# A change to a kernel

A Trainium2 kernel in Tile for eight cores. Each change is traced through the code before it is run; then its result is given, and at the end why.

## The inputs

From the reference program:

~~~python
D_MODEL = 1024
BATCH = 1
SEQ = 2048
DEPTH = 2
CTX_LEN = 256
GRID_W = 64
INNER = D_MODEL
HEAD_DIM = 64
A_WIDTH = INNER // 2
B_WIDTH = INNER - A_WIDTH
B_HEADS = B_WIDTH // HEAD_DIM
B_KV_HEADS = B_HEADS // 4
KV_WIDTH = B_KV_HEADS * HEAD_DIM
CONV_WIDTH = 31
Q_BLOCK = 128
ROPE_THETA = 10000.0
C_WIDTH = INNER // 2
C_GROUPS = 4
C_GROUP_DIM = C_WIDTH // C_GROUPS
D_WIDTH = INNER - C_WIDTH
D_HEADS = D_WIDTH // HEAD_DIM
NA_ROWS = 8
NA_COLS = 16
EPS = 1e-6
NEG_INF = -1e30
N_AB = (DEPTH + 1) // 2
N_CD = DEPTH // 2
AB_Q_OFF = 2 * A_WIDTH
AB_K_OFF = AB_Q_OFF + B_WIDTH
AB_V_OFF = AB_K_OFF + KV_WIDTH
AB_Z_OFF = AB_V_OFF + KV_WIDTH
AB_IN = AB_Z_OFF + INNER
CD_Q_OFF = C_WIDTH
CD_K_OFF = CD_Q_OFF + D_WIDTH
CD_V_OFF = CD_K_OFF + D_WIDTH
CD_Z_OFF = CD_V_OFF + D_WIDTH
CD_IN = CD_Z_OFF + INNER
kernel_name = "hybrid_prefix_dit_conv_gqa_fnet_natten"
_drawn_inputs = setup_float32
def setup_float32(seed: int = 0) -> dict:
    key = jax.random.key(0)
    ks = iter(jax.random.split(key, 32))
    nrm = lambda shape, s: jax.random.normal(next(ks), shape, jnp.float32) * s
    gain = lambda shape: 1.0 + nrm(shape, 0.05)
    return {
        "x": nrm((BATCH, SEQ, D_MODEL), 1.0),
        "c": nrm((BATCH, D_MODEL), 1.0),
        "ctx": nrm((BATCH, CTX_LEN, D_MODEL), 1.0),
        "c_ctx": nrm((D_MODEL,), 1.0),
        "ab_w_ada": nrm((N_AB, D_MODEL, 3 * D_MODEL), 0.5 * D_MODEL ** -0.5),
        "ab_b_ada": nrm((N_AB, 3 * D_MODEL), 0.01),
        "ab_norm_g": gain((N_AB, D_MODEL)),
        "ab_w_in": nrm((N_AB, D_MODEL, AB_IN), D_MODEL ** -0.5),
        "ab_conv_w": nrm((N_AB, CONV_WIDTH, A_WIDTH), CONV_WIDTH ** -0.5),
        "ab_conv_b": nrm((N_AB, A_WIDTH), 0.01),
        "ab_ln_g": gain((N_AB, A_WIDTH)),
        "ab_ln_b": nrm((N_AB, A_WIDTH), 0.01),
        "ab_q_norm_g": gain((N_AB, HEAD_DIM)),
        "ab_k_norm_g": gain((N_AB, HEAD_DIM)),
        "ab_w_out": nrm((N_AB, INNER, D_MODEL), INNER ** -0.5),
        "cd_w_ada": nrm((N_CD, D_MODEL, 3 * D_MODEL), 0.5 * D_MODEL ** -0.5),
        "cd_b_ada": nrm((N_CD, 3 * D_MODEL), 0.01),
        "cd_norm_g": gain((N_CD, D_MODEL)),
        "cd_w_in": nrm((N_CD, D_MODEL, CD_IN), D_MODEL ** -0.5),
        "cd_w_fourier": nrm((N_CD, C_GROUPS, C_GROUP_DIM, C_GROUP_DIM), C_GROUP_DIM ** -0.5),
        "cd_rpb": nrm((N_CD, D_HEADS, 2 * NA_ROWS - 1, 2 * NA_COLS - 1), 0.1),
        "cd_w_out": nrm((N_CD, INNER, D_MODEL), INNER ** -0.5),
        "final_norm_g": gain((D_MODEL,)),
    }
def setup_float32(seed=0):
    import zlib
    import numpy as np
    out = dict(_drawn_inputs(seed))
    spreads = {}
    factors = {'ctx': 4.538,
     'ab_b_ada': 8.0,
     'ab_norm_g': 8.0,
     'ab_conv_b': 8.0,
     'ab_ln_g': 8.0,
     'ab_ln_b': 8.0,
     'ab_q_norm_g': 8.0,
     'ab_k_norm_g': 8.0,
     'cd_b_ada': 8.0,
     'cd_norm_g': 7.412,
     'cd_rpb': 8.0}
    for name, (base, spread) in spreads.items():
        noise = np.random.default_rng([zlib.crc32(name.encode()), seed]).standard_normal(out[name].shape)
        drawn = base * np.exp(spread * noise) if base else spread * noise
        out[name] = __import__('jax').numpy.asarray(drawn.astype(out[name].dtype))
    for name, factor in factors.items():
        out[name] = (out[name] * factor).astype(out[name].dtype)
    return out
def setup_inputs():
    return {k: jnp.asarray(v).astype(jnp.bfloat16) for k, v in setup_float32(0).items()}
~~~

## The kernel

This version passes the check below. Parts that the changes do not touch are left out, as marked.

~~~python
from itertools import chain
import numpy as np
import ml_dtypes
import concourse.bass as bass
from concourse import mybir
from concourse.libnrt import PhysicalAddress, get_dma_mask_from_physical, logical_to_physical_core_id
F32 = mybir.dt.float32
F32R = mybir.dt.float32r
BF = mybir.dt.bfloat16
F16 = mybir.dt.float16
OP = mybir.AluOpType
AF = mybir.ActivationFunctionType
AX = mybir.AxisListType
ALL = ("core_a", "core_b", "hbm")
GROUPS = [list(range(8))]
ARMS = 512
def _route(arm, rank):
    first = arm.logical - arm.logical % 8
    dst = logical_to_physical_core_id(first + rank, arm.node_id_4, trn_type="TRN2")
    pa = PhysicalAddress.from_phys(dst, node_id=arm.node_id_4)
    return pa, get_dma_mask_from_physical(arm.pa.phys, dst)
def _halo_arrivals(arm, rank):
    first = arm.logical - arm.logical % 8
    phys = [logical_to_physical_core_id(first + r, arm.node_id_4, trn_type="TRN2") for r in range(8)]
    total = 0
    for src in ((rank - 1) % 8, rank, (rank + 1) % 8):
        mask = 0xFFFF
        for dst in ((src - 1) % 8, (src + 1) % 8):
            mask &= get_dma_mask_from_physical(phys[src], phys[dst])
        total += bin(mask).count("1")
    return total
def _arrivals(arm, senders, rank):
    first = arm.logical - arm.logical % 8
    phys = [logical_to_physical_core_id(first + r, arm.node_id_4, trn_type="TRN2") for r in range(8)]
    return sum(bin(get_dma_mask_from_physical(phys[r], phys[rank])).count("1") for r in senders)
def input_shard_spec():
    return {
        "ab_w_ada": (None, None, ALL),
        "ab_b_ada": (None, ALL),
        "cd_w_ada": (None, None, ALL),
        "cd_b_ada": (None, ALL),
    }
def _tables():
    d = np.arange(128) % 64
    i = d // 2
    inv = 10000.0 ** (-np.arange(16, dtype=np.float64) / 16.0)
    rope = np.zeros((8, 128, 2, 288), np.float32)
    for p in range(8):
        t = 256 * p + np.arange(256)
        row, col = t // 64, t % 64
        ang = np.where((i < 16)[:, None], row[None, :] * inv[i % 16][:, None], col[None, :] * inv[i % 16][:, None])
        sgn = np.where(d % 2 == 0, -1.0, 1.0)[:, None]
        rope[p, :, 0, :256] = np.cos(ang)
        rope[p, :, 1, :256] = np.sin(ang) * sgn
        rope[p, :, 0, 256:] = 1.0
    mask = np.full((8, 2, 128, 12, 40), -1e30, np.float32)
    for p in range(8):
        for b in range(2):
            for r in range(4):
                for c in range(32):
                    qr, qc = 4 * p + r, 32 * b + c
                    rs = min(max(qr - 4, 0), 24)
                    cs = min(max(qc - 8, 0), 48)
                    for kr in range(12):
                        ka = 4 * p - 4 + kr
                        if rs <= ka < rs + 8:
                            lo, hi = cs - 24 * b, cs + 16 - 24 * b
                            mask[p, b, 32 * r + 31 - c, kr, lo:hi] = 0.0
    mask = mask.reshape(8, 2, 128, 3, 4, 40).swapaxes(3, 4)
    l = np.arange(2048)
    ang = 2 * np.pi * ((l[:, None] * l[None, :]) % 2048) / 2048.0
    cs = np.stack([np.cos(ang), np.sin(ang)], 1)[:1024] / 32.0
    cs = cs.reshape(8, 128, 2, 8, 4, 2, 16, 2)
    cs = cs.transpose(3, 1, 7, 0, 2, 5, 4, 6)
    cs = np.ascontiguousarray(cs.reshape(8, 128, 16, 256)).astype(np.float16)
    c = np.arange(128)
    a = 2 * np.pi * ((c[:, None] * c[None, :]) % 128) / 128.0
    cdft = np.concatenate([np.cos(a), np.sin(a)], 1).astype(np.float16)
    ident = np.eye(128, dtype=np.float32)
    rev = np.zeros((128, 128), np.float32)
    for r in range(4):
        for k in range(32):
            rev[32 * r + 31 - k, 32 * r + k] = 1.0
    blk = np.zeros((128, 128), np.float32)
    blk[:64, :64] = blk[64:, 64:] = 1.0 / 64.0
    delta = np.eye(8, dtype=np.float32)
    sel = np.zeros((128, 32), np.float32)
    for t in range(4):
        sel[32 * t:32 * t + 32] = 0.5 * np.eye(32)
    flags = np.ones((8, 128, 4), np.float32)
    flags[0, :, 0] = flags[0, :, 2] = 0.0
    flags[7, :, 1] = flags[7, :, 3] = 0.0
    bf = ml_dtypes.bfloat16
    return dict(
        rope=rope, mask=mask.reshape(8, 2, 128, 480).astype(bf), dft=cs, cdft=cdft,
        ident=ident.astype(bf), rev=rev.astype(bf), blk=blk, delta=delta, flags=flags, sel=sel.astype(bf),
        zpad=np.zeros((1, 128), bf),
    )
def kernel(tc, ins, outs):
    nc = tc.nc
    out = outs[0]
    T = {k: nc.inline_tensor(v, name="tb_" + k) for k, v in _tables().items()}
    pid = nc.sync.partition_id()
    order = {"on": False, "act": False}
    class Queue:
        def __init__(self, eng, key):
            self.eng, self.key = eng, key
        def __getattr__(self, name):
            call = getattr(self.eng, name)
            def run(*a, **k):
                ins = call(*a, **k)
                return tc.keep_in_program_order(ins) if order[self.key] else ins
            return run
    V, A, PE = nc.vector, Queue(nc.scalar, "act"), Queue(nc.tensor, "on")
    G, S = nc.gpsimd, nc.sync
    mm = PE.matmul
    from contextlib import ExitStack
    rp = nc.dram_tensor("rp_scratch", [3848], BF)
    def after(first, second):
        tc.add_manual_dep(first.ins, second.ins.name, mybir.DependencyInfo(mybir.DependencyClass.NoSync, mybir.DependencyReason.DATA), reason="order")
    def hold(first, second):
        for one in second if isinstance(second, list) else [second]:
            tc.add_manual_dep(first.ins, one.ins.name, mybir.DependencyInfo(mybir.DependencyClass.Sync, mybir.DependencyReason.DATA), reason="order")
    def rsq(o, i, scale=1.0, behind=None):
        pre = None
        if behind is not None:
            with tc.issue_after(behind.ins):
                pre = A.preload_act_table_set("natural_log_exp_and_others")
        ln = A.activation(o, i, AF.Ln, bias=epst[0:i.shape[0], 0:1], scale=scale)
        if pre is not None:
            after(ln, pre)
        A.activation(o, o, AF.Exp, scale=-0.5)
    def gather(pairs, ns=None):
        with tc.collective(replica_groups=GROUPS, shared_outs=[s for *_, s in pairs], sems=1) as cc:
            (recv,) = cc.sems
            inc = 0
            for o, i, pat, s in pairs:
                inc += cc.remote_dma_broadcast_einops(o, i, remote_sem=recv, repeat=pat)
            cc.wait_inc(recv, inc, acquire=[s for *_, s in pairs], expected_ns=ns)
    def weave(main, *sides):
        sides = [[g, n, n] for g, n in sides]
        for i, _ in enumerate(main):
            for sd in sides:
                sd[2] -= 1
                while sd[2] <= 0:
                    sd[2] += sd[1]
                    if next(sd[0], StopIteration) is StopIteration:
                        sd[2] = 10 ** 9
        for sd in sides:
            for _ in sd[0]:
                pass
    def late_start(gen, n):
        for _ in range(n):
            yield
        yield from gen
    with ExitStack() as es:
# ... lines 157 to 160 left out
        epst = cp.tile([128, 1], F32, name="epst")
        V.memset(epst[:], 1e-6)
        win = wp.tile([128, 8, 3072], BF, name="win", tag="win")
        wout = wp.tile([128, 8, 1024], BF, name="wout", tag="wout")
        P32 = cp.tile([128, 64], F32, name="P32")
        P32b = cp.tile([128, 64], F32, name="P32b")
        MC = cp.tile([128, 4, 2, 128], F16, name="MC")
        C32 = cp.tile([128, 16], F32, name="C32")
        ADA = pp_.tile([128, 2, 2, 24], F32, name="ADA")
        x1T = pp_.tile([128, 8, 288], F32, name="x1T")
        r1 = pp_.tile([128, 288], F32, name="r1")
        w1 = e1.enter_context(tc.sbuf_pool(name="w1", bufs=1))
        cpar = cp.tile([16, 128], BF, name="cpar")
        params = cp.tile([64, 128], BF, name="params")
        cw = w1.tile([128, 4, 32], BF, name="cw")
        V.memset(params[:], 0.0)
        V.memset(cw[:], 0.0)
        def rows(eng, dst, r0, src, n):
            eng.dma_start(out=dst[r0:r0 + n, :], in_=src.rearrange("(n c) -> n c", c=128))
# ... lines 180 to 182 left out
        ident = cp.tile([128, 128], BF, name="ident")
        S.dma_start(out=ident[:], in_=T["ident"][:])
        wada = [w1.tile([128, 8, 384], BF, name=f"wada{L}", tag="wada", bufs=1) for L in range(1)]
        S.dma_start(out=wada[0][:], in_=ins["ab_w_ada"][0].rearrange("(k p) n -> p k n", p=128))
        rows(A, params, 16, ins["ab_norm_g"][0], 8)
        rows(A, params, 40, ins["ab_b_ada"][0], 3)
        for r, nm in ((58, "ab_q_norm_g"), (59, "ab_k_norm_g")):
            A.dma_start(out=params[r:r + 1, :].rearrange("p (a d) -> p a d", a=2), in_=bass.AP(ins[nm][0:1].tensor, 0, [[64, 1], [0, 2], [1, 64]]))
        params2 = cp.tile([64, 128], BF, name="params2")
        V.memset(params2[:], 0.0)
# ... lines 193 to 200 left out
        xt = [cp.tile([128, 1024], BF, name=f"xt{i}") for i in range(3)]
# ... lines 202 to 212 left out
        rope = w1.tile([128, 2, 288], F32, name="rope")
        S.dma_start(out=rope[:], in_=T["rope"][bass.ds(pid, 1)].rearrange("o p a t -> (o p) a t"))
        blk32 = w1.tile([128, 128], F32, name="blk32")
        S.dma_start(out=blk32[:], in_=T["blk"][:])
        blk = w1.tile([128, 128], F32R, name="blk")
        V.tensor_copy(blk[:], blk32[:])
        S.dma_start(out=win[:, :, 1024:1536], in_=w_in[:, :, 1024:1536])
        for t in range(4):
            n = 8 if t < 3 else 7
            S.dma_start(out=cw[0:16 * n, t, :], in_=bass.AP(ins["ab_conv_w"][0:1].tensor, 512 * t, [[2048, n], [32, 16], [1, 32]]))
        sel = w1.tile([128, 32], BF, name="sel")
        S.dma_start(out=sel[:], in_=T["sel"][:])
        S.dma_start(out=win[:, :, 0:1024], in_=w_in[:, :, 0:1024])
        flags = w1.tile([128, 4], F32, name="flags")
        S.dma_start(out=flags[:], in_=T["flags"][bass.ds(pid, 1)].rearrange("o p a -> (o p) a"))
        identh = cp.tile([128, 128], F16, name="identh")
        V.tensor_copy(identh[:], ident[:])
        ones1k = cp.tile([128, 128], BF, name="ones1k")
        V.memset(ones1k[:], 1.0 / 1024)
        ones512f = w1.tile([128, 128], F32, name="ones512f")
        V.memset(ones512f[:], 1.0 / 512)
        ones512 = w1.tile([128, 128], F32R, name="ones512")
        V.tensor_copy(ones512[:], ones512f[:])
        with e1:
            ps1 = e1.enter_context(tc.psum_pool(name="ps1", bufs=1))
            def pt(shape=(128, 512), dt=F32, tag="T", bufs=2):
                return ps1.tile(list(shape), dt, name="ps" + tag, tag=tag, bufs=bufs)
            pps = pt(dt=BF, shape=(128, 1024))
            PE.transpose(pps[:, 0:16], cpar[:], ident[0:16, 0:16])
            V.tensor_copy(C32[:], pps[:, 0:16])
            pps = pt(dt=BF, shape=(128, 1024))
            PE.transpose(pps[:, 0:64], params[:], ident[0:64, 0:64])
            V.tensor_copy(P32[:], pps[:, 0:64])
            def late_params():
                pps = pt(dt=BF, shape=(128, 1024))
                PE.transpose(pps[:, 0:64], params2[:], ident[0:64, 0:64])
                for a, b in ((24, 40), (43, 58)):
                    V.tensor_copy(P32b[:, a:b], pps[:, a:b])
            sc = w1.tile([128, 16], F32, name="sc")
# ... lines 252 to 254 left out
            cs4 = w1.tile([128, 8, 4], F16, name="cs4")
# ... lines 256 to 259 left out
            def ada(L):
                adm = w1.tile([128, 3, 2], F32, name=f"adm{L}")
# ... lines 262 to 266 left out
                avs = w1.tile([128, 3, 4], F32, name=f"avs{L}")
# ... lines 268 to 271 left out
                adg = w1.tile([128, 8, 6], F32, name=f"adg{L}")
                gather([(adg[:], adm[:].rearrange("p a b -> p (a b)"), "R p f -> S p R f", adg[:])])
                return lambda: ada_use(L, pb, adg)
            def ada_use(L, pb, adg):
                adv = adg[:].rearrange("p r (j c) -> p r j c", j=3)
                for c in range(2):
                    V.tensor_copy(ADA[:, L, c, :].rearrange("p (r j) -> p r j", j=3), adv[:, :, :, c])
                    V.scalar_tensor_tensor(out=ADA[:, L, c, 8:16], in0=ADA[:, L, c, 8:16], scalar=1.0,
                                           in1=pb[:, 16 + 8 * L:24 + 8 * L], op0=OP.add, op1=OP.mult)
                    V.tensor_scalar(out=ADA[:, L, c, 16:24], in0=ADA[:, L, c, 16:24], scalar1=0.5, scalar2=None, op0=OP.mult)
            ada(0)()
            dg = []
            for i in range(3):
                n = 128 if i < 2 else 96
                junk = w1.tile([128, 1024], BF, name="junk", tag="junk", bufs=1)
                ss = w1.tile([128, 1], F32, name=f"ss{i}")
                A.activation(junk[0:n], xt[i][0:n], AF.Square, accum_out=ss[0:n])
                rs = w1.tile([128, 1], F32, name=f"rs{i}")
                rsq(rs[0:n], ss[0:n], 1.0 / 1024, behind=th if i == 0 else None)
                df = w1.tile([128, 128], F32, name=f"df{i}")
                dh = w1.tile([128, 128], BF, name=f"dh{i}")
                dl = w1.tile([128, 128], BF, name=f"dl{i}")
                V.tensor_scalar(out=df[0:n], in0=ident[0:n], scalar1=rs[0:n, 0:1], scalar2=None, op0=OP.mult)
                V.tensor_copy(dh[0:n], df[0:n])
                V.tensor_tensor(out=dl[0:n], in0=df[0:n], in1=dh[0:n], op=OP.subtract)
                dg.append((dh, dl))
            H = w1.tile([128, 8, 352], F16, name="H", tag="big1")
            HL = w1.tile([128, 8, 288], F16, name="HL", tag="big2")
            for k in range(8):
                hp = pt(tag="AB"[k % 2])
                ks = slice(128 * k, 128 * k + 128)
                for d in range(2):
                    st, sp = d == 0, d == 1
                    mm(hp[:, 0:32], xt[2][0:96, ks], dg[2][d][0:96, 0:32], start=st, stop=False, skip_group_check=True)
                    mm(hp[:, 32:160], xt[0][:, ks], dg[0][d][:], start=False, stop=False, skip_group_check=True)
                    mm(hp[:, 160:288], xt[1][:, ks], dg[1][d][:], start=False, stop=False, skip_group_check=True)
                    mm(hp[:, 288:352], xt[2][0:96, ks], dg[2][d][0:96, 32:96], start=False, stop=sp, skip_group_check=True)
                h32 = w1.tile([128, 352], F32, name="h32", tag="h32", bufs=2)
# ... lines 310 to 313 left out
            def silu2_ps(o, i):
                n = i.shape[1]
                tt = w1.tile([128, 288], F32, name="tt", tag="sh", bufs=2)
                last["tanh"] = A.activation(tt[:, 0:n], i, AF.Tanh, scale=0.5)
                V.scalar_tensor_tensor(out=o, in0=tt[:, 0:n], scalar=1.0, in1=i, op0=OP.add, op1=OP.mult)
            last = {}
            gq = w1.tile([128, 2], F32, name="gq")
# ... lines 321 to 323 left out
            QA = w1.tile([128, 8, 288], F32R, name="QA")
            KA = w1.tile([128, 2, 8, 288], F32R, name="KA")
            KP = w1.tile([128, 288], F32R, name="KP")
            VP = w1.tile([128, 288], F16, name="VP")
# ... lines 328 to 331 left out
            def qk(col, gi):
# ... lines 333 to 337 left out
                sq = w1.tile([128, 288], F32R, name="sq", tag="sq", bufs=4)
# ... lines 339 to 341 left out
                rst = w1.tile([128, 288], F32, name="rst", tag="rst", bufs=2)
                rsq(rst[:], pm[:, 0:288])
                qg = w1.tile([128, 288], F32, name="qg", tag="qg", bufs=2)
                V.scalar_tensor_tensor(out=qg[:], in0=ps[:, 0:288], scalar=gq[:, gi:gi + 1], in1=rst[:], op0=OP.mult, op1=OP.mult)
                sh = w1.tile([128, 288], F32, name="sh", tag="sh", bufs=2)
# ... lines 347 to 349 left out
                o = KP if gi else w1.tile([128, 288], F32R, name="qr", tag="sq", bufs=4)
                V.tensor_tensor(out=o[:], in0=qg[:], in1=sh[:], op=OP.add)
                return o
            with tc.high_priority():
# ... lines 354 to 361 left out
                VG = w1.tile([128, 8, 288], F16, name="VG")
# ... lines 363 to 374 left out
            DG = w1.tile([128, 128, 32], BF, name="DG")
            def taps():
                wps = pt(dt=BF, shape=(128, 1024))
                PE.transpose(wps[:, 0:128], cw[:].rearrange("p a b -> p (a b)"), ident[:])
                wtap = w1.tile([128, 128], BF, name="wtap")
                V.tensor_copy(wtap[:], wps[:, 0:128])
                for q in range(4):
                    w = slice(32 * q, 32 * q + 32)
                    one = G.tensor_tensor(out=DG[:, w], in0=wtap[:, w].unsqueeze(2).broadcast_to([128, 32, 32]), in1=sel[:].unsqueeze(1).broadcast_to([128, 32, 32]), op=OP.mult)
                    after(one, last["rope"])
            late_params()
            taps()
            U = w1.tile([128, 4, 352], F16, name="U")
            uh = w1.tile([128, 4, 64], F32, name="uh")
            SZ = w1.tile([128, 8, 288], F16, name="SZ")
            xT = w1.tile([128, 8, 288], BF, name="xT", tag="wada")
            US = w1.tile([128, 16, 352], F16, name="US")
            Y = w1.tile([128, 8, 288], F16, name="Y", tag="big2")
            acc = []
            def conv_in():
                def gate(c, pa, pg):
                    sg = w1.tile([128, 352], F32, name="sg", tag="h32", bufs=2)
                    A.activation(sg[:], pg[:, 0:352], AF.Tanh, scale=0.5)
                    for o, a, b in ((U[:, c, 16:272], 32, 288), (U[:, c, 304:336], 288, 320), (uh[:, c, 0:32], 0, 32), (uh[:, c, 32:64], 320, 352)):
                        V.scalar_tensor_tensor(out=o, in0=sg[:, a:b], scalar=1.0, in1=pa[:, a:b], op0=OP.add, op1=OP.mult)
# ... lines 400 to 418 left out
            def z_part():
                todo = None
                for c in range(9):
                    if todo:
                        silu2_ps(*todo)
                    if c < 8:
                        pz = pt(tag="TC"[c % 2])
                        for k in range(8):
                            mm(pz[:, 0:288], win[:, k, 1792 + 128 * c:1920 + 128 * c], H[:, k, 32:320], start=(k == 0), stop=(k == 7))
                        todo = SZ[:, c, :], pz[:, 0:288]
                        yield
            def conv():
                cacc = w1.tile([128, 4, 288], F32, name="cacc", tag="big1")
                acc.extend(cacc[:, c, :] for c in range(4))
                todo = None
                def evac(c, pc):
                    A.activation(acc[c][:, 0:256], pc[:, 0:256], AF.Identity, bias=P32b[:, 54 + c:55 + c])
                    A.activation(acc[c][:, 256:288], pc[:, 288:320], AF.Identity, bias=P32b[:, 54 + c:55 + c])
# ... lines 437 to 447 left out
                for c in range(4):
                    ar = w1.tile([128, 288], F32R, name="ar", tag="sq", bufs=4)
# ... lines 450 to 457 left out
                for c in range(4):
                    V.tensor_tensor(out=acc[c], in0=acc[c], in1=pm[:, 0:288], op=OP.subtract)
                    ar = w1.tile([128, 288], F32R, name="ar2", tag="sq", bufs=4)
# ... lines 461 to 467 left out
                lr = w1.tile([128, 288], F32, name="lr", tag="rst", bufs=2)
# ... lines 469 to 474 left out
            def conv_out():
                for c in range(4):
                    tt = w1.tile([128, 288], F32, name="tt", tag="sh", bufs=2)
                    A.activation(tt[:], acc[c], AF.Abs)
                    A.activation(tt[:], tt[:], AF.Exp, scale=-1.0)
                    A.activation(tt[:], tt[:], AF.Ln, bias=1.0)
                    V.scalar_tensor_tensor(out=tt[:], in0=acc[c], scalar=0.0, in1=tt[:], op0=OP.min, op1=OP.subtract)
                    A.activation(tt[:], tt[:], AF.Exp)
                    V.tensor_tensor(out=acc[c], in0=acc[c], in1=SZ[:, c, :], op=OP.mult)
                    yield
                    V.scalar_tensor_tensor(out=Y[:, c, :], in0=tt[:], scalar=1.0, in1=acc[c], op0=OP.mult, op1=OP.mult)
# ... lines 486 to 510 left out
            KAC = w1.tile([128, 2, 256], F32R, name="KAC")
            sent = V.tensor_copy(KAC[:].rearrange("p i (r t) -> p i r t", r=8), KA[:, :, :, 256:288])
            wada.append(w1.tile([128, 8, 384], BF, name="wada1", tag="wada", bufs=1))
            hold(S.dma_start(out=wada[1][:], in_=ins["cd_w_ada"][0].rearrange("(k p) n -> p k n", p=128)), sent)
            hold(S.dma_start(out=win[:, :, 1792:2816], in_=w_in[:, :, 1792:2816]), sent)
            delta = w1.tile([8, 8], F32, name="delta")
            hold(S.dma_start(out=delta[:], in_=T["delta"][:]), sent)
            hold(S.dma_start(out=wout[:], in_=ins["ab_w_out"][0].rearrange("(k p) n -> p k n", p=128)), sent)
            rev = cp.tile([128, 128], BF, name="rev")
            S.dma_start(out=rev[:], in_=T["rev"][:])
            cdft = cp.tile([128, 256], F16, name="cdft")
            S.dma_start(out=cdft[:], in_=T["cdft"][:])
            wf = cp.tile([128, 4, 128], BF, name="wf")
# ... lines 524 to 527 left out
            QC = w1.tile([128, 4, 32], F32R, name="QC")
# ... lines 529 to 531 left out
            VA = w1.tile([128, 18, 2, 128], F16, name="VA")
            G.memset(VA[:, :, :, 64:128], 1.0)
            VCt = w1.tile([128, 256], F16, name="VCt")
            def prepare_values():
                yield
                V.tensor_copy(VCt[:].rearrange("p (r t) -> p r t", r=8), VG[:, :, 256:288])
                for kv in range(2):
                    V.tensor_copy(VA[:, 0:16, kv, 0:64].rearrange("p (r t) d -> p r t d", t=2),
                                  VG[:, :, 0:256].rearrange("p r (t v) -> p r t v", t=2)[:, :, :, 64 * kv:64 * kv + 64])
                for g in range(2):
                    yield
                    vt = pt(tag="C")
                    mm(vt[:, 0:128], VCt[:, 128 * g:128 * g + 128], identh[:], start=True, stop=True)
                    V.tensor_copy(VA[:, 16 + g, :, 0:64], vt[:, 0:128].rearrange("p (a d) -> p a d", a=2))
            def keys(t, tc_, i, ch):
                if ch < 16:
                    return t[:, i, ch // 2, 128 * (ch % 2):128 * (ch % 2) + 128]
                g = ch - 16
                return tc_[:, i, 128 * g:128 * g + 128]
            def second_pass(units, tags="B"):
# ... lines 552 to 555 left out
                def normalise(ac, kv, qs, n):
                    rc = w1.tile([64, 512], F32, name="rc", tag="rc", bufs=1)
                    A.activation(rc[:, 0:n], ac[64:128, 0:n], AF.Ln)
                    A.activation(rc[:, 0:n], rc[:, 0:n], AF.Exp, scale=-1.0)
                    V.tensor_tensor(out=rc[:, 0:n], in0=ac[0:64, 0:n], in1=rc[:, 0:n], op=OP.mult)
                    m = n // 4
                    for j in range(4):
                        h = 4 * kv + j
                        s = slice(64 * (h % 2), 64 * (h % 2) + 64)
                        V.tensor_tensor(out=Y[s, 4 + h // 2, qs], in0=rc[:, m * j:m * j + m], in1=SZ[s, 4 + h // 2, qs], op=OP.mult)
                def values(u, ch, st, sp, P):
                    kv, qs, n = u[0:3]
                    if st:
                        acs[kv, n] = pt(tag="C" if n == 512 else "A")
                    ac = acs[kv, n]
                    mm(ac[:, 0:n], VA[:, ch, kv, :], P[:, 0:n], start=st, stop=sp)
                    if sp:
                        with tc.high_priority():
                            normalise(ac, kv, qs, n)
                for u, ch, st, sp in items + [(None,) * 4] * 2:
                    now = None
                    if u:
# ... lines 578 to 584 left out
                        P = w1.tile([128, 512], F16, name="P", tag="P", bufs=4)
# ... lines 586 to 595 left out
            def first_pass(qb):
                n_step = 0
                qs = slice(128 * qb, 128 * qb + 128)
                mx = w1.tile([128, 8, 5], F32, name="mx", tag="mx", bufs=2)
                for i in range(4):
                    for g in range(5):
# ... lines 602 to 611 left out
                        for kv in range(2):
                            n = 512 if g < 4 else 256
                            m = mx[:, 4 * kv + i, g:g + 1]
                            if g < 2 and qb == 0:
                                sb = win[:, 4 * (i % 2) + 2 * kv:4 * (i % 2) + 2 * kv + 2, 1024:1536]
                                A.copy(sb[:, g, :], tiles[kv][:])
                                if g == 1:
                                    V.tensor_scalar(out=sb, in0=sb, scalar1=-3e38, scalar2=-3e38, op0=OP.max, op1=OP.max, accum_out=m)
                            else:
                                V.tensor_reduce(out=m, in_=tiles[kv][:, 0:n], axis=AX.X, op=OP.max)
                        yield
                mb = w1.tile([128, 8], BF, name="mb", tag="mb", bufs=2)
                V.tensor_reduce(out=mb[:], in_=mx[:, :, 1 - qb:5], axis=AX.X, op=OP.max, negate=True)
                yield
                tp = pt(tag="A", dt=BF, shape=(128, 1024))
                PE.transpose(tp[0:8, 0:128], mb[:], ident[:])
                for kv in range(2):
                    hq = slice(4 * kv, 4 * kv + 4)
# ... lines 630 to 634 left out
            def ctx_attention():
                cq = slice(256, 288)
                mxc = w1.tile([128, 2], BF, name="mxc")
                for kv in range(2):
                    s1 = pt(tag="A")
                    hs = slice(64 * kv, 64 * kv + 64)
                    mm(s1[:, 0:256], QC[hs].rearrange("p h q -> p (h q)"), KAC[hs, kv, :], start=True, stop=True)
                    V.tensor_reduce(out=mxc[:, kv:kv + 1], in_=s1[:, 0:256], axis=AX.X, op=OP.max, negate=True)
                yield
                tp = pt(tag="A", dt=BF, shape=(128, 1024))
                PE.transpose(tp[0:2, 0:128], mxc[:], ident[:])
                for kv in range(2):
                    r0 = 64 if kv == 0 else 0
# ... lines 648 to 651 left out
            def ada_late():
                last["ada"] = ada(1)
                yield
            order["on"] = True
            weave(first_pass(0), (chain(front, ada_late(), z_part()), 1.6), (chain(prepare_values(), late_start(x_part(), 4)), 1.0))
            with tc.issue_after(last["tanh"].ins):
# ... lines 658 to 661 left out
            last["ada"]()
            order["act"] = False
            def residual(o, po, a, b):
                for c, lo, hi in ((0, a, min(b, 256)), (1, 256, b)):
                    if lo < hi:
                        V.scalar_tensor_tensor(out=x1T[:, o, lo:hi], in0=po[:, lo - a:hi - a], scalar=ADA[:, 0, c, 16 + o:17 + o], in1=xT[:, o, lo:hi], op0=OP.mult, op1=OP.add)
                sq = w1.tile([128, 160], BF, name="sqb", tag="P", bufs=4)
                A.activation(sq[:, 0:b - a], x1T[:, o, a:b], AF.Square)
                return sq
# ... lines 671 to 683 left out
        win2 = wp.tile([128, 8, 3072], BF, name="win2", tag="win")
# ... lines 685 to 687 left out
        with ExitStack() as e2:
            ps2 = e2.enter_context(tc.psum_pool(name="ps2", bufs=1))
            w2 = e2.enter_context(tc.sbuf_pool(name="w2", bufs=1))
            def pt(shape=(128, 512), dt=F32, tag="T", bufs=2):
                if tag in "OF":
                    bufs = 1
                return ps2.tile(list(shape), dt, name="ps" + tag, tag=tag, bufs=bufs)
            raw = []
            BM = [w2.tile([128, 8, 480], BF, name=f"BM{b}") for b in range(2)]
            msk = w2.tile([128, 2, 480], BF, name="msk")
            rpt = rp[0:1].tensor
            S.dma_start(out=msk[:], in_=T["mask"][bass.ds(pid, 1)].rearrange("o b p f -> (o p) b f"))
            for b in range(2):
                rw = w2.tile([128, 8, 384], BF, name=f"raw{b}", tag="raw")
# ... lines 702 to 705 left out
            CS = w2.tile([128, 16, 256], F16, name="CS")
            FGB = w2.tile([128, 1024], BF, name="FGB")
            S.dma_start(out=FGB[:], in_=bass.AP(ins["final_norm_g"][0:1].tensor, 0, [[0, 128], [1, 1024]]))
            H2 = w2.tile([128, 8, 288], F16, name="H2", tag="H2")
            x1h = w2.tile([128, 8, 2, 128], F16, name="x1h")
            FP = w2.tile([128, 1024 + 256], F16, name="FP")
            KW = w2.tile([128, 3, 4, 256], F16, name="KW")
            VW = [w2.tile([120, 4, 512], F16, name=f"VW{b}") for b in range(2)]
            VO = w2.tile([128, 2, 512], F16, name="VO")
            for t, (lo, hi) in enumerate(((0, 128), (128, 288))):
                for k in range(8):
                    hn = w2.tile([128, 160], F32, name="hn", tag="hn", bufs=4)
# ... lines 718 to 721 left out
            def own_values(t):
                pv = pt(tag="OF"[t])
                for k in range(8):
                    mm(pv[:], H2[:, k, 128 * t:128 * t + 128], win2[:, k, 1536:2048], start=(k == 0), stop=(k == 7))
                A.copy(VO[:, t, :], pv[:])
# ... lines 727 to 735 left out
            FG = w2.tile([128, 8, 1024], F16, name="FG")
            CG = w2.tile([128, 8, 256], F16, name="CG")
            cx = ExitStack()
            cc = cx.enter_context(tc.collective(replica_groups=GROUPS, shared_outs=[FG[:], CG[:], KW[:], VW[0][:], VW[1][:]], sems=3))
            inc = cc.remote_dma_broadcast_einops(FG[:], FP[:, 0:1024], remote_sem=cc.sems[0], repeat="R p f -> S p R f")
            cc.wait_inc(cc.sems[0], inc, acquire=[FG[:]])
            S.dma_start(out=CS[:], in_=T["dft"][bass.ds(pid, 1)].rearrange("o p j l -> (o p) j l"))
            FE = w2.tile([128, 4, 1024], F16, name="FE")
# ... lines 744 to 747 left out
            wout2 = wp.tile([128, 8, 1024], BF, name="wout2", tag="wout")
            for k in range(0, 8, 4):
                hold(S.dma_start(out=wout2[:, k:k + 4, :], in_=ins["cd_w_out"][0].rearrange("(k p) n -> p k n", p=128)[:, k:k + 4, :]), here)
            GW = wout2[:].bitcast(F16)
            GB = w2.tile([128, 1024], F16, name="GB")
            onesh = w2.tile([128, 128], F16, name="onesh")
            G.memset(onesh[:], 1.0)
            dgts = []
            for o in range(8):
                dgts.append(w2.tile([128, 128], F16, name="dgt", tag="dgt", bufs=8))
# ... lines 758 to 768 left out
            V.tensor_copy(FP[:, 1152:1280], pc[:, 0:128])
            inc = cc.remote_dma_broadcast_einops(CG[:], FP[:, 1024:1280], remote_sem=cc.sems[1], repeat="R p f -> S p R f")
            cc.wait_inc(cc.sems[1], inc, acquire=[CG[:]])
            own_values(1)
            with cx:
                recv = cc.sems[2]
                for arm in tc.SwitchCoreId([mybir.EngineType.Pool], n=ARMS):
                    rank = arm.logical % 8
                    (pv, m0), (nx, m1) = _route(arm, (rank - 1) % 8), _route(arm, (rank + 1) % 8)
                    def to(slot, own):
                        cores = [(2, pv), (0, nx)] + [(1, arm.pa)] * own
                        return [bass.Dst(slot(s), rid=pa.rid, pnc=pa.pnc, write_sem=recv.sem) for s, pa in cores]
                    pieces = [([bass.Src(KW[:, 1].rearrange("p c t -> p (c t)"))], to(lambda s: KW[:, s].rearrange("p c t -> p (c t)"), False))]
                    for b in range(2):
                        for r in range(4):
# ... lines 784 to 787 left out
            for n in range(2):
                pg = pt(tag="OF"[n])
                for o in range(4):
                    mm(pg[:, 128 * o:128 * o + 128], onesh[:], dgts[4 * n + o][:], start=True, stop=True)
                A.copy(GB[:, 512 * n:512 * n + 512], pg[:])
            QT = w2.tile([128, 4, 2, 128], F16, name="QT")
            for c in range(4):
# ... lines 795 to 799 left out
            def bias(b, h):
                rv = raw[b][:, h, 0:372].rearrange("p (a c) -> p a c", c=31)
                full = bass.AP(rv.tensor, rv.offset, [list(rv.ap[0]), [31, 4], [124, 3], [1, 40]])
                V.tensor_tensor(out=BM[b][:, h, :].rearrange("p (r s c) -> p r s c", s=3, c=40), in0=full,
                                in1=msk[:, b, :].rearrange("p (r s c) -> p r s c", s=3, c=40), op=OP.add)
            for h in range(8):
                bias(0, h)
            def lazy():
                for k in range(8):
                    after(V.tensor_tensor(out=GW[:, k, :], in0=wout2[:, k, :], in1=GB[:], op=OP.mult), held["max"])
                    bias(1, k)
                    yield
            SZ2 = w2.tile([128, 8, 2, 128], F16, name="SZ2")
            for c in range(8):
# ... lines 814 to 816 left out
                tt = w2.tile([128, 256], F32, name="tt2", tag="tt2", bufs=2)
# ... lines 818 to 825 left out
            late = wp.tile([128, 24576], BF, name="late", tag="win")
            OG = late[:, 0:16384].rearrange("p (b n r c) -> p b n r c", b=2, n=2, r=8)
            PTs = [late[:, 16384 + 768 * i:17152 + 768 * i].bitcast(F16).rearrange("p (j q) -> p j q", j=6) for i in range(4)]
            OB = [[late[:, 20480 + 1024 * b + 512 * n:20992 + 1024 * b + 512 * n] for n in range(2)] for b in range(2)]
            keeps = [late[:, 22528 + 1024 * n:23552 + 1024 * n].bitcast(F32) for n in range(2)]
            Y2 = w2.tile([128, 8, 2, 128], F16, name="Y2")
            YF = w2.tile([128, 4, 512], F16, name="YF", tag="raw")
            def fourier():
                def mix(g):
                    py = pt()
                    mm(py[:, 0:256], MC[:, g, 0, :], YF[:, g, 0:256], start=True, stop=False)
                    mm(py[:, 0:256], MC[:, g, 1, :], YF[:, g, 256:512], start=False, stop=True)
                    V.tensor_tensor(out=Y2[:, g, :, :], in0=py[:, 0:256].rearrange("p (b q) -> p b q", b=2), in1=SZ2[:, g, :, :], op=OP.mult)
                for g in range(4):
                    pf = pt(tag="F")
                    for par in range(2):
                        src = (FE[:], FG[:, 4:8])[par]
                        for j in range(8):
                            mm(pf[:, 256 * par:256 * par + 256], src[:, j // 2, 512 * (j % 2) + 128 * g:512 * (j % 2) + 128 * g + 128], CS[:, 8 * par + j, :], start=(j == 0), stop=(j == 7))
                            if j % 4 == 3 and j < 7:
                                yield
                                if g and not par:
                                    mix(g - 1)
                        A.copy(YF[:, g, :].rearrange("p (q two) -> p two q", two=2)[:, par], pf[:, 256 * par:256 * par + 256])
                        yield
                mix(3)
                yield
            HS = [slice(0, 64), slice(64, 128)]
            held = {}
            def scores(b, h):
                c, e = h // 2, h % 2
                s = pt(shape=(128, 1024), tag="S")
                mm(s[:, 32:512], rev[:], BM[b][:, h, :], start=True, stop=False)
                kr = KW[HS[e], :, c, :].rearrange("p s (r w) -> p r s w", r=4)[:, :, :, 24 * b:24 * b + 40]
                mm(s[:, 32:512], QT[HS[e], c, b, :], kr, start=False, stop=True)
                mm(s[:, 512:768], QT[HS[e], c, b, :], CG[HS[e], :, 32 * c:32 * c + 32], start=True, stop=True)
                nm = w2.tile([128, 1], F32, name="nm", tag="nm", bufs=4)
                held["max"] = V.tensor_reduce(out=nm[:], in_=s[:, 32:768], axis=AX.X, op=OP.max, negate=True)
                P = w2.tile([128, 736], F16, name="P2", tag="P2", bufs=4)
                rs = w2.tile([128, 1], F32, name="rs2", tag="rs2", bufs=4)
                ex = A.activation(P[:], s[:, 32:768], AF.Exp, bias=nm[:, 0:1], accum_out=rs[:])
                if (b, h) == (0, 0):
                    after(ex, pre2)
                V.reciprocal(rs[:], rs[:])
                dgl = w2.tile([128, 128], F16, name="dgl", tag="dgl", bufs=4)
                V.tensor_scalar(out=dgl[:], in0=identh[:], scalar1=rs[:, 0:1], scalar2=None, op0=OP.mult)
                held[b, h] = P, dgl
            def turned(b, h):
                P, dgl = held.pop((b, h))
                PT = PTs[h % 4]
                pa = pt()
                for j in range(4):
                    mm(pa[0:120, 128 * j:128 * j + 128], P[:, 120 * j:120 * j + 120], dgl[:], start=True, stop=True)
                (V.tensor_copy, A.copy)[h % 2](PT[0:120, 0:4, :], pa[0:120, :].rearrange("p (j q) -> p j q", j=4))
                pb = pt()
                for j in range(2):
                    mm(pb[:, 128 * j:128 * j + 128], P[:, 480 + 128 * j:608 + 128 * j], dgl[:], start=True, stop=True)
                A.copy(PT[:, 4:6, :], pb[:, 0:256].rearrange("p (j q) -> p j q", j=2))
            def values(b, h):
                c, e = h // 2, h % 2
                PT = PTs[h % 4]
                if e == 0:
                    held["po"] = pt(tag="O")
                po = held["po"][:, 128 * e:128 * e + 128]
                cs = slice(128 * c, 128 * c + 128)
                for j in range(4):
                    mm(po, VW[b][:, j, cs], PT[0:120, j, :], start=(j == 0), stop=False)
                for j in range(2):
                    mm(po, VC[:, j, cs], PT[:, 4 + j, :], start=False, stop=(j == 1))
                V.tensor_tensor(out=Y2[HS[e], 4 + c, b, :], in0=po[HS[e]], in1=SZ2[HS[e], 4 + c, b, :], op=OP.mult)
            VC = w2.tile([128, 2, 512], F16, name="VC")
            VCT = w2.tile([128, 4, 256], F16, name="VCT", tag="hn2")
            def ctx_values():
                V.tensor_copy(VCT[:].rearrange("p c (r t) -> p r c t", r=8), CG[:, :, 128:256].rearrange("p r (c t) -> p r c t", c=4))
                for g in range(2):
                    vt = pt()
                    for c in range(4):
                        mm(vt[:, 128 * c:128 * c + 128], VCT[:, c, 128 * g:128 * g + 128], identh[:], start=True, stop=True)
                    V.tensor_copy(VC[:, g, :], vt[:])
            def natten():
                heads = [(b, h) for b in range(2) for h in range(8)]
                for i in range(18):
                    if i < 16:
                        scores(*heads[i])
                        if i == 1:
                            ctx_values()
                        yield
                    if 0 <= i - 2:
                        turned(*heads[i - 2])
                        yield
                    if 0 <= i - 3:
                        values(*heads[i - 3])
                        yield
            of = out if len(out.shape) == 2 else out[0]
            ofv = of.rearrange("(r l b w) c -> b l w r c", r=8, l=4, b=2)
            def project(b, po, n, ks, first=True, final=True):
                if first:
                    for o in range(4):
                        mm(po[:, 128 * o:128 * o + 128], x1h[:, 4 * n + o, b, :], identh[:], start=(o == 0), stop=False, skip_group_check=True)
                    yield
                for k in ks:
                    mm(po[:], Y2[:, k, b, :], GW[:, k, 512 * n:512 * n + 512], start=False, stop=(k == ks[-1] and final), skip_group_check=True)
                    if k % 2:
                        yield
            def square(b, po, n):
                ss = w2.tile([128, 1], F32, name="sse", tag="sse", bufs=4)
                junk = w2.tile([128, 512], BF, name="junk2", tag="junk2", bufs=2)
                A.activation(junk[:], po, AF.Square, accum_out=ss[:])
                return ss
            def finish(b, srcs, ss):
                V.tensor_tensor(out=ss[0][:], in0=ss[0][:], in1=ss[1][:], op=OP.add)
                rs = w2.tile([128, 1], F32, name="rse", tag="rse", bufs=2)
                rsq(rs[:], ss[0][:], 1.0 / 1024)
                for n in range(2):
                    V.scalar_tensor_tensor(out=OB[b][n], in0=srcs[n], scalar=rs[:, 0:1], in1=FGB[:, 512 * n:512 * n + 512], op0=OP.mult, op1=OP.mult)
                if True:
                    recv = co.sems[2 * b:2 * b + 2]
                    for arm in tc.SwitchCoreId([mybir.EngineType.Pool, mybir.EngineType.SP], n=ARMS):
                        pa, mask = _route(arm, 0)
                        rank = arm.logical % 8
                        for n in range(2):
                            co.remote_dma(OG[:, b, n, rank], OB[b][n], remote_sem=recv[n], pid=pa.pnc, routing_id=pa.rid, dma_engine_mask=mask)
                        if rank == 0:
                            for n in range(2):
                                co.wait_inc(recv[n], _arrivals(arm, range(8), 0), acquire=[OG[:, b, n]])
                            for n in range(2):
                                for i in range(4):
                                    S.dma_start(out=ofv[b, i][:, :, 512 * n:512 * n + 512], in_=OG[32 * i:32 * i + 32, b, n])
            def first_half():
                ss, srcs = [], []
                for n in range(2):
                    po = pt(tag="F")
                    yield from project(0, po, n, list(range(8)))
                    V.tensor_copy(keeps[n], po[:])
                    ss.append(square(0, keeps[n], n))
                    srcs.append(keeps[n])
                    yield
                finish(0, srcs, ss)
            cx = ExitStack()
            co = cx.enter_context(tc.collective(replica_groups=GROUPS, shared_outs=[OG], sems=5))
            seen = co.remote_sem_update_broadcast(co.sems[4]).ins
            weave(natten(), (chain(fourier(), late_start(first_half(), 8)), 1.0), (lazy(), 2.2))
            po = pt(tag="S", shape=(128, 1024))
            for n in range(2):
                for _ in project(1, po[:, 512 * n:512 * n + 512], n, list(range(7)), final=False):
                    pass
            values(1, 7)
            ss = []
            for n in range(2):
                for _ in project(1, po[:, 512 * n:512 * n + 512], n, [7], first=False):
                    pass
                ss.append(square(1, po[:, 512 * n:512 * n + 512], n))
            finish(1, [po[:, 512 * n:512 * n + 512] for n in range(2)], ss)
            co.wait_inc(co.sems[4], seen.remote_sem_inc(), acquire=[OG])
            cx.close()
~~~

## The check

Each version is built for the chip and then run in the instruction-level simulator with its race detector on. The run must end, and the outputs must be finite and agree with the reference within bounds. A version can fail by a data race, a semaphore race, a deadlock, NaN or inf, wrong values, a read of memory that it has not written, or a refusal by the build. The simulator fills memory that was never written with NaN and refuses most reads of bytes that still belong to an earlier tile. Tile gives a tile its slot at its first write; tiles of one tag take their slots in the order in which the code first writes them, while other ready work may be reordered; a deadlock over slots is found when the kernel is built.

## Change 1, to the kernel above

~~~diff
--- before.py
+++ after.py
@@ -101,7 +101,7 @@
     out = outs[0]
     T = {k: nc.inline_tensor(v, name="tb_" + k) for k, v in _tables().items()}
     pid = nc.sync.partition_id()
-    order = {"on": False, "act": False}
+    order = {"on": False, "act": False, "dve": False}
     class Queue:
         def __init__(self, eng, key):
             self.eng, self.key = eng, key
@@ -111,7 +111,7 @@
                 ins = call(*a, **k)
                 return tc.keep_in_program_order(ins) if order[self.key] else ins
             return run
-    V, A, PE = nc.vector, Queue(nc.scalar, "act"), Queue(nc.tensor, "on")
+    V, A, PE = Queue(nc.vector, "dve"), Queue(nc.scalar, "act"), Queue(nc.tensor, "on")
     G, S = nc.gpsimd, nc.sync
     mm = PE.matmul
     from contextlib import ExitStack
@@ -861,11 +861,17 @@
                 mm(s[:, 512:768], QT[HS[e], c, b, :], CG[HS[e], :, 32 * c:32 * c + 32], start=True, stop=True)
                 nm = w2.tile([128, 1], F32, name="nm", tag="nm", bufs=4)
                 held["max"] = V.tensor_reduce(out=nm[:], in_=s[:, 32:768], axis=AX.X, op=OP.max, negate=True)
+                held["s", b, h] = s, nm
+            def exps(b, h):
+                s, nm = held.pop(("s", b, h))
                 P = w2.tile([128, 736], F16, name="P2", tag="P2", bufs=4)
                 rs = w2.tile([128, 1], F32, name="rs2", tag="rs2", bufs=4)
                 ex = A.activation(P[:], s[:, 32:768], AF.Exp, bias=nm[:, 0:1], accum_out=rs[:])
                 if (b, h) == (0, 0):
                     after(ex, pre2)
+                held["s", b, h] = P, rs
+            def scales(b, h):
+                P, rs = held.pop(("s", b, h))
                 V.reciprocal(rs[:], rs[:])
                 dgl = w2.tile([128, 128], F16, name="dgl", tag="dgl", bufs=4)
                 V.tensor_scalar(out=dgl[:], in0=identh[:], scalar1=rs[:, 0:1], scalar2=None, op0=OP.mult)
@@ -910,9 +916,13 @@
                         if i == 1:
                             ctx_values()
                         yield
+                    if 0 <= i - 1 < 16:
+                        scales(*heads[i - 1])
                     if 0 <= i - 2:
                         turned(*heads[i - 2])
                         yield
+                    if i < 16:
+                        exps(*heads[i])
                     if 0 <= i - 3:
                         values(*heads[i - 3])
                         yield
@@ -964,6 +974,7 @@
             cx = ExitStack()
             co = cx.enter_context(tc.collective(replica_groups=GROUPS, shared_outs=[OG], sems=5))
             seen = co.remote_sem_update_broadcast(co.sems[4]).ins
+            order["act"] = order["dve"] = True
             weave(natten(), (chain(fourier(), late_start(first_half(), 8)), 1.0), (lazy(), 2.2))
             po = pt(tag="S", shape=(128, 1024))
             for n in range(2):
~~~

### Trace

1. The diff, hunk by hunk.
   - `order` gains the key `"dve"`, False at first.
   - `V` becomes `Queue(nc.vector, "dve")`, so every `V` call passes through `run`.
   - `scores` now ends after `held["max"]` and stores `s, nm`. `exps` makes `P`, `rs` (tags P2, rs2, SBUF) and reads `s` (PSUM tag S). `scales` writes `rs` and `dgl` and stores `held[b, h]`.
   - `natten` calls `scales(i-1)` before `turned(i-2)`, and `exps(i)` before `values(i-3)`. No yield is added or removed.
   - `order["act"] = order["dve"] = True` is set just before the weave. It covers the weave and everything after it.

2. Wrapper. While the flag is False, `run` returns the call's own result. While it is True, it returns `tc.keep_in_program_order(ins)`. Would `held["max"].ins` still exist? `last["tanh"] = A.activation(...)` and its `.ins` go through the same class, but the line that first sets `"act"` is left out. Nothing printed makes the returned object differ, so no fault is shown here.

3. Keys and loop trips.
   - i=0: `scores(0)` stores `("s",0,0)`. After the yield, the `scales` guard is false and `exps(0)` pops the pair and stores `P, rs`.
   - i=1: `scores(1)`, `ctx_values`, yield, `scales(0)`, `exps(1)`.
   - i=2: `scores(2)`, yield, `scales(1)`, `turned(0)`, yield, `exps(2)`.
   - i=16: `scales(15)`, `turned(14)`, `values(13)`.
   - i=17: `turned(15)`, `values(14)`; `values(1, 7)` follows outside.
   - Each pop finds the pair stored just before it. Data order within a head is still max, exp, reciprocal, scaled identity, turn.

4. Rotating slots of the moved tiles.
   - Tag S has two slots. `s(i+2)` is written at `scores(i+2)`, and `s(i)` was last read by `exps(i)`, two iterations earlier.
   - `P(i)` is written in iteration i and last read in `turned(i)` at i+2, under four slots.
   - `dgl(i)` lives from i+1 to i+2. `nm` and `rs` live for less than four iterations.
   - Tag O is taken at even heads and last read at the following odd head. Tag F is held by `pf` and then by `po`, one after the other.
   - None of these needs a release that lies later in the code.

5. Operand legality. `exps` reads PSUM and writes SBUF on the Scalar engine. `scales` works in SBUF on the Vector engine with a `[P,1]` scalar. No operand kind is new. The reciprocal of `rs` crosses engines after the accumulator output, and Tile tracks that dependency. This part closes.

6. Three engines are now each held to code order in the weave. The question is whether any kept instruction waits on a slot whose release comes later in the code. One tag remains outside the rotation of step 4: `"raw"`.
   - `rw = w2.tile([128, 8, 384], BF, name=f"raw{b}", tag="raw")` makes two tiles.
   - `YF = w2.tile([128, 4, 512], F16, name="YF", tag="raw")` makes a third.
   - No `bufs` is given, and `w2 = ... tc.sbuf_pool(name="w2", bufs=1)`. All three share one slot, in the order raw0, raw1, YF.
   - The writes of `rw` are in left-out lines, but `bias` reads `raw[b]` under that index, so raw0 serves b=0 and raw1 serves b=1.

7. Releases. raw0 is read by `bias(0, h)` for h=0..7, before the weave and before the flag is set. They free the slot for raw1. raw1 is read by `bias(1, k)`, k=0..7, which `lazy()` emits inside the weave. YF gets the slot only after all eight of those Vector adds.

8. First write of YF, by trips of the weave. The `fourier` side has period 1.0, so it steps after every main trip.
   - Step 1: g=0, par=0, up to j=3, then yield.
   - Step 2: j=4..7, then `A.copy(YF[:, g, :]...)`, the first write of YF.

   `lazy` has period 2.2. The counter runs 1.2, 0.2, -0.8, so k=0 comes on trip 3. It then runs 1.4, 0.4, -0.6, so k=1 comes on trip 5. The last, k=7, comes on trip 18. In the code, the first write of YF therefore precedes every reader of raw1.

9. Did that order harm the earlier version? `bias(1, k)` needs only raw1 and `msk`; the NoSync edge to `held["max"]` is on the GW multiply alone. With `V` free to reorder, those adds could run ahead of the heads' Vector work. `A.copy` to YF could also wait without holding back the exponentials. PE was the only ordered one of the three, if nothing left out turned it off, and the bias adds did not depend on it. So the tag sharing was feasible there.

10. The same code with order on A and V.
    - Trip 2, main: `exps(0)`, `scores(1)`, `ctx_values`. Side: `A.copy` to YF. It becomes the next kept Scalar instruction after `exps(0)`.
    - Trip 3, main: `scales(0)`, `exps(1)`, `scores(2)`. Side: `lazy` k=0 with `bias(1, 0)`. On the Scalar queue `exps(1)` stands behind `A.copy` to YF.
    - Trip 4, main: `scales(1)`, `turned(0)`. The Vector reciprocal reads the `rs` that `exps(1)` writes.
    - Trip 5: `lazy` k=1 with `bias(1, 1)`, a kept Vector instruction behind the reciprocal of `scales(1)`.

    The edges are: `A.copy` to YF waits for the release of raw1; the release waits for `bias(1, 1)`; that add stands behind `scales(1)`; `scales(1)` needs `exps(1)`; `exps(1)` stands behind `A.copy` to YF. The loop is closed.

11. Is there a way out? A second slot would break the cycle, but `bufs=1` is the pool's value and the tag gets no other on the printed lines. An early first write of raw1 does not help, since its readers are what hold the slot. With the tags and the code order as they stand, only reordering A or V would help, and the flags forbid it. PE adds a second loop: `mix(0)` at step 6 reads YF, and later `scores` matmuls stand behind it in PE order, if the left-out lines leave `"on"` set. The first loop does not need that.

12. Remaining places. `finish` uses A (in `rsq`) and V in code order, with inputs from earlier instructions. The tail `po` of tag S takes a slot last read by an earlier exponential. The collective semaphores and waits are unchanged. No data or semaphore race appears.

13. Weighing. The split of softmax into three functions is sound in data and slots. The fault lies in the newly enforced order: `A.copy` into YF waits for the single `raw` slot, whose readers `bias(1, k)` now sit behind Vector work that needs Scalar instructions queued after that copy. It does not depend on timing, so the expected failure is a slot deadlock reported while the kernel is built.

Verdict before the run: it deadlocks (chance of passing: 4 in 100).

### Result

The version deadlocked.

~~~text
concourse.bass_interp.DeadlockException: Deadlock detected!
Tile YF_3567 (needed by I-3610, InstTensorCopy from kernel.py::111) is waiting for a slot of tag 'raw' of pool 'w2' (bufs=1); all of that tag's slots are held by raw1_2132.
If the tiles on a line above must be live at the same time, raise bufs= for their tag or give some of them another tag.
Core 0, ins I-3616, InstActivation from kernel.py::111 deadlocked waiting for instruction I-3610, InstTensorCopy from kernel.py::111 to start in instruction I-3616
Core 0, ins I-3623, InstMatmult from kernel.py::111 deadlocked waiting for instruction I-3610, InstTensorCopy from kernel.py::111 to complete in instruction I-3623
Core 0, ins I-3631, InstTensorScalarPtr from kernel.py::111 deadlocked waiting for instru
~~~

## Trying a fix

Step 10 found this loop. `YF_3567`, first written by I-3610, waits for the slot of `raw1_2132`; activation I-3616 waits for I-3610 to start. The message is cut at `InstTensorScalarPtr`. `YF` needs a slot whose readers precede the weave: `H2` offers 4608 bytes for 4096.

~~~diff
--- before.py
+++ after.py
@@ -830,5 +830,5 @@
             keeps = [late[:, 22528 + 1024 * n:23552 + 1024 * n].bitcast(F32) for n in range(2)]
             Y2 = w2.tile([128, 8, 2, 128], F16, name="Y2")
-            YF = w2.tile([128, 4, 512], F16, name="YF", tag="raw")
+            YF = w2.tile([128, 4, 512], F16, name="YF", tag="H2")
             def fourier():
                 def mix(g):
~~~

No printed line of the weave reads `H2`, so the first `A.copy` into `YF` no longer waits for `bias(1, k)`, and both ordered queues stay. No space is added: `YF` fits the `H2` slot. The risk is a left-out tile of tag `H2`, which no weave line names, or a second slot loop. Tags S, T, O and F are each released before their next need in code order, so a pass is likely. Chance of passing: 87 in 100.

The patched version was refused by the build.

~~~text
[INTERNAL_ERROR] [NCC_INLA001] Unhandled exception with message: === BIR verification failed ===
Reason: Instruction output is consumed by FP32r matmult I-687 but is not rounded to FP32r
Instruction: I-461
Opcode: RemoteDMABroadcastHostgenTriggerAnt
Instruction Source: (RemoteDMABroadcastHostgenTriggerAnt: I-461)Source Kernel "test_kernel:timed_kernel"File "kernel.py",line 138
~~~

### A second try, on top of the first

The run shows no slot deadlock, only a build refusal. I-461 is the remote broadcast in `gather`, line 138. I-687 is an FP32r matmul reading its output. `adg` is F32 and feeds only `ADA`; the output is therefore likely `KA`, whose gather is left out: it copies `KP` and rounds nothing. Neither the change nor the first patch touches these lines, so what exposed the refusal is unproved. This repair gives gathered bytes no FP32r consumer. `KA` and its printed partner `QA` become F32, with `KP`, the source of `KA`. `KAC` is copied from `KA` and meets `QC` in `ctx_attention`, so both follow and no printed matmul mixes the dtypes. Widths stay four bytes.

~~~diff
--- before.py
+++ after.py
@@ -322,7 +322,7 @@
             V.tensor_copy(gq[:, 1:2], P32[:, 59:60])
             swap = [j ^ 1 for j in range(32)]
-            QA = w1.tile([128, 8, 288], F32R, name="QA")
-            KA = w1.tile([128, 2, 8, 288], F32R, name="KA")
-            KP = w1.tile([128, 288], F32R, name="KP")
+            QA = w1.tile([128, 8, 288], F32, name="QA")
+            KA = w1.tile([128, 2, 8, 288], F32, name="KA")
+            KP = w1.tile([128, 288], F32, name="KP")
             VP = w1.tile([128, 288], F16, name="VP")
             G.memset(QA[64:128, 0:4].bitcast(F32), 0.0)
@@ -509,5 +509,5 @@
                 next(front)
             order["on"] = False
-            KAC = w1.tile([128, 2, 256], F32R, name="KAC")
+            KAC = w1.tile([128, 2, 256], F32, name="KAC")
             sent = V.tensor_copy(KAC[:].rearrange("p i (r t) -> p i r t", r=8), KA[:, :, :, 256:288])
             wada.append(w1.tile([128, 8, 384], BF, name="wada1", tag="wada", bufs=1))
@@ -526,5 +526,5 @@
             S.dma_start(out=rp[3752:3848], in_=T["zpad"][0, 0:96])
             S.dma_start(out=rp[32:3752], in_=ins["cd_rpb"][0].rearrange("h a b -> (h a b)"))
-            QC = w1.tile([128, 4, 32], F32R, name="QC")
+            QC = w1.tile([128, 4, 32], F32, name="QC")
             for kv in range(2):
                 hs = slice(64 * kv, 64 * kv + 64)
~~~

With five tiles in F32, a score matmul on gathered keys no longer asks for rounded input, and every tile keeps its bytes and slot. The values only gain precision. The risk is a left-out line that pairs one of the five with an F32R operand, or that the named output is another tile. The order flags and the slot of `YF` stay as patched. These unseen lines make the outcome about even. Chance of passing: 50 in 100.

The patched version passed the check.

The run confirms that the patches together pass; it was not run on a chip. Giving `YF` another slot cures the slot loop and keeps both flags. The five F32 tiles give up FP32r on matmuls that the change never touched. That `KA` was the refused output was a guess at left-out lines; the pass fits it, but the five tiles were changed together, so the run does not show which of them mattered. The `YF` patch was run alone and was refused by the build; the F32 edits were never run without it. "its printed partner `QA`" is false: no printed matmul pairs `QA` with `KA`.

## Why change 1 failed

A tile on a one-slot tag waits for all readers of the earlier tile. If program order puts one of those readers behind work that needs the new tile's first write, or that is itself queued behind that write, neither can start. Here `exps(1)` does not read `YF`; it only stands behind the copy in the Scalar queue. The slot rule comes from the code and the message. In the first kernel Scalar and Vector were free to reorder, so the adds could run ahead of the copy.

The build refusal after the first patch has another rule: by its message, the FP32r matmul I-687 consumes the output of the remote broadcast I-461, which is not rounded to FP32r. What exposed it here is not shown.

The deadlocked build stops while the instructions are being ordered, so no program exists and nothing reaches a chip.

The trace in hindsight. The forecast was right, and by the true cause: steps 6 to 10 found the slot, its holder and the loop. The trips recount: `YF`'s copy on trip 2, `bias(1, 0)` on 3, `bias(1, 1)` on 5, `bias(1, 7)` on 18.

Step 6 is false in "One tag remains outside the rotation of step 4". Tag `T` (`turned`, `mix`, `ctx_values`) and `hn2` (`VCT`) were also unexamined, as were `sse`, `rse` and `junk2`.

Step 11's second loop, through `mix(0)`, hangs on the same copy; the patched version keeps that dependence and passes.

Step 2's doubt about the wrapper's return and step 12's claim on `finish` are settled by the patched version, which leaves both as the change made them. The FP32r refusal was not foreseen in the trace.

To carry over. When a change holds more engines to program order, list every tag with fewer slots than tiles. Check that all uses of the old tile precede the new tile's first write, or do not depend, through data or through a queue, on that write or on work that comes after it.
